# A change to a kernel

A Trainium2 kernel in raw Bass. Each change is traced through the code before it is run; then its result is given, and at the end why.

## The inputs

From the reference program:

~~~python
D_MODEL = 1024
BATCH = 1
SEQ = 1024
DEPTH = 1
HEAD_DIM = 64
QBLK = 128
RMS_EPS = 1e-6
NEG = -1e30
FORCE = 1e30
A_HEADS = 4
A_QK = HEAD_DIM // 2
A_V = HEAD_DIM
B_HEADS = 4
B_KV = 2
B_WINDOW = 128
C_HEADS = 8
C_KV = 2
CMP_LEN = 32
CMP_STRIDE = 16
CMP_HID = 128
SLC_LEN = 64
SLC_TOPN = 8
SLC_QBLK = 64
C_WINDOW = 512
A_W = A_HEADS * A_V
B_W = B_HEADS * HEAD_DIM
C_W = C_HEADS * HEAD_DIM
D_MIX = A_W + B_W + C_W
KV_B = B_KV * HEAD_DIM
KV_C = C_KV * HEAD_DIM
N_GATES = 3 * C_HEADS
SPLIT_SIZES = (A_W, A_W, A_W, A_W, B_W, KV_B, KV_B, B_W, C_W, KV_C, KV_C, KV_C, KV_C, KV_C, KV_C, N_GATES, C_W)
IN_COLS = 4 * A_W + 2 * B_W + 2 * KV_B + 2 * C_W + 6 * KV_C + N_GATES
kernel_name = 'hybrid_diffattn_swa_nsa_parallel_heads'
_drawn_inputs = setup_inputs
def setup_inputs(seed: int = 0) -> dict:
    key = jax.random.key(seed)
    ks = jax.random.split(key, 17)
    f32 = jnp.float32
    nrm = lambda k, shape, sc: jax.random.normal(k, shape, dtype=f32) * sc
    return {
        'x': nrm(ks[0], (BATCH, SEQ, D_MODEL), 1.0),
        'norm_w': 1.0 + nrm(ks[1], (DEPTH, D_MODEL), 0.02),
        'w_in': nrm(ks[2], (DEPTH, D_MODEL, IN_COLS), D_MODEL ** -0.5),
        'w_out': nrm(ks[3], (DEPTH, D_MIX, D_MODEL), D_MIX ** -0.5),
        'diff_lq1': nrm(ks[4], (DEPTH, A_QK), 0.1),
        'diff_lk1': nrm(ks[5], (DEPTH, A_QK), 0.1),
        'diff_lq2': nrm(ks[6], (DEPTH, A_QK), 0.1),
        'diff_lk2': nrm(ks[7], (DEPTH, A_QK), 0.1),
        'diff_subln': 1.0 + nrm(ks[8], (DEPTH, A_V), 0.02),
        'sinks': nrm(ks[9], (DEPTH, B_HEADS), 1.0),
        'cmp_pe_k': nrm(ks[10], (DEPTH, CMP_LEN, HEAD_DIM), 0.1),
        'cmp_pe_v': nrm(ks[11], (DEPTH, CMP_LEN, HEAD_DIM), 0.1),
        'cmp_wk1': nrm(ks[12], (DEPTH, CMP_LEN * HEAD_DIM, CMP_HID), (CMP_LEN * HEAD_DIM) ** -0.5),
        'cmp_wk2': nrm(ks[13], (DEPTH, CMP_HID, HEAD_DIM), CMP_HID ** -0.5),
        'cmp_wv1': nrm(ks[14], (DEPTH, CMP_LEN * HEAD_DIM, CMP_HID), (CMP_LEN * HEAD_DIM) ** -0.5),
        'cmp_wv2': nrm(ks[15], (DEPTH, CMP_HID, HEAD_DIM), CMP_HID ** -0.5),
        'final_norm': 1.0 + nrm(ks[16], (D_MODEL,), 0.02),
    }
def setup_inputs(seed=0):
    import zlib
    import numpy as np
    out = dict(_drawn_inputs(seed))
    spreads = {}
    factors = {'norm_w': 4.959,
     'diff_lq1': 4.69,
     'diff_lk1': 5.856,
     'diff_lq2': 8.0,
     'diff_lk2': 8.0,
     'diff_subln': 8.0,
     'sinks': 8.0,
     'cmp_pe_k': 8.0,
     'cmp_pe_v': 4.816,
     'cmp_wk1': 3.094,
     'cmp_wk2': 3.08,
     'final_norm': 2.86}
    for name, (base, spread) in spreads.items():
        noise = np.random.default_rng([zlib.crc32(name.encode()), seed]).standard_normal(out[name].shape)
        drawn = base * np.exp(spread * noise) if base else spread * noise
        out[name] = jnp.asarray(drawn.astype(out[name].dtype))
    for name, factor in factors.items():
        out[name] = (out[name] * factor).astype(out[name].dtype)
    return out
~~~

## The kernel

This version passes the check below. Parts that the changes do not touch are left out, as marked.

~~~python
from contextlib import ExitStack
import numpy as np
import concourse.bass as bass
from concourse import mybir
F32 = mybir.dt.float32
F32R = mybir.dt.float32r
F16 = mybir.dt.float16
BF16 = mybir.dt.bfloat16
I32 = mybir.dt.int32
ALU = mybir.AluOpType
ACT = mybir.ActivationFunctionType
AX = mybir.AxisListType
P = 128
D = 1024
S = 1024
KT = D // P
NT = S // P
HD = 64
# ... lines 19 to 23 left out
PSCALE = 2.0 ** 14
A_H, B_H, C_H, KV = 4, 4, 8, 2
RC = C_H // KV
LAM_INIT = 0.2
QT_ORDER = (7, 3, 6, 2, 5, 1, 4, 0)
CW = 640
BW = 256
NCMP = 63
SEL_T = 4
# ... lines 33 to 35 left out
KWKC, VC, QA, KA, QB, KBKS, QC, GATE = 0, 2, (3, 5), (4, 6), 7, 9, 11, 15
CHUNKS = 23
FIRST_OF = {"start": 0, "diff": 7, "swa": 16, "cmp": 18}
# ... lines 39 to 53 left out
    def link(self, ins):
        ins.then_inc(self.sem, 1)
        self.n += 1
        self.eng.wait_ge(self.sem, self.start + self.n)
# ... lines 58 to 62 left out
class FillSignals:
    def __init__(self, nc, ctx):
        def sem(name):
            return ctx.enter_context(nc.semaphore(name))
# ... lines 67 to 71 left out
class Seams:
    def __init__(self, nc, ctx):
        def sem(name):
            return ctx.enter_context(nc.semaphore(name))
# ... lines 76 to 82 left out
        self.n_scored, self.n_valued, self.n_headed = sem("n_scored"), sem("n_valued"), sem("n_headed")
        self.n_added, self.n_a_pool, self.w_loaded = sem("n_added"), sem("n_a_squared_then_normed"), sem("w_out_loaded")
class Filler:
    def __init__(self, nc, sig, ring, w_feat, xh, xl, banks, first, last, feat_dram, gate_dram):
        self.nc, self.ring, self.w, self.xh, self.xl, self.banks = nc, ring, w_feat, xh, xl, banks
        self.first, self.last, self.feat, self.gate = first, last, feat_dram, gate_dram
        self.halves = 2 * (last - first)
        self.sig, self.loads, self.splits, self.before, self.tanhs = sig, sig.loads, sig.splits, sig.halves, sig.tanhs
# ... lines 91 to 129 left out
        bank = self.banks[u % len(self.banks)]
# ... lines 131 to 142 left out
    def copy_out(self, act, u, scale=1.0):
# ... lines 144 to 147 left out
    def gate_tanh(self, act, u):
        act.wait_ge(self.sig.done, self.before + u + 1)
        act.wait_ge(self.sig.stored[u % 2], self.stores + 16 * (u // 2))
        self.nc.scalar.activation(self.ring.stage[:, u % 2, :], self.banks[u % len(self.banks)][:, :], ACT.Tanh,
                                  scale=0.5).then_inc(self.sig.tanh, 1)
# ... lines 153 to 168 left out
def start_phase(nc, sig, x, x_turned, norm_col, identity, w_val_a, w_val_b, w_feat, feat_dram, w1, w2k, w2v, pe_pairs, ident, xh, xl,
# ... lines 170 to 181 left out
    LAST = FIRST_OF["diff"]
# ... lines 183 to 187 left out
    with ExitStack() as ctx:
        def sb(name, shape):
            return ctx.enter_context(nc.sbuf_tensor(name, shape, F32))
        def sem(name):
            return ctx.enter_context(nc.semaphore(name))
# ... lines 193 to 206 left out
        tp = [ctx.enter_context(nc.psum_tensor(f"features{i}", [P, 512], F32)) for i in range(4)]
# ... lines 208 to 234 left out
        def turned(i):
# ... lines 236 to 326 left out
        def _(act):
# ... lines 328 to 368 left out
            def first_part(s, i):
# ... lines 370 to 372 left out
                for v, at, out in value_parts(s, i, 0):
                    nc.scalar.activation(out, by_head(nat[q % 4], at, out.shape[1]), ACT.Copy,
                                         scale=rv[:, i, v:v + 1]).then_inc(v_first, 1)
# ... lines 376 to 380 left out
            def evacuate_high(c):
                if c == SPLIT[0]:
                    act.wait_ge(consts_in, 16 * 9)
                for h in range(2):
                    act.wait_ge(f_done, 2 * c + h + 1)
                    act.wait_ge(f_out[h], 16 * c)
                    nc.scalar.activation(ring.stage[:, h, :].bitcast(F32R), tp[(2 * c + h) % 4][:, :], ACT.Copy,
                                         scale=qsc[:, 4 + QA.index(c):5 + QA.index(c)] if c in QA else 1.0).then_inc(part_high, 1)
# ... lines 389 to 452 left out
        def _(dve):
# ... lines 454 to 495 left out
            def evacuate_low(c):
                for h, copied in ((0, left), (1, right)):
# ... lines 498 to 500 left out
                    scale = qsc[:, 4 + QA.index(c):5 + QA.index(c)] if c in QA else 1.0
# ... lines 502 to 700 left out
def softmax_chunks(tiles_of_unit):
    runs = [chunks_of(t) for t in tiles_of_unit]
    before = [0]
    for r in runs:
        before.append(before[-1] + len(r))
    return runs, before
def transpose_run(pe, nc, dst, src, run, first, ident):
    for j, kt in enumerate(run):
        c = (kt - first) * P
        mm = nc.tensor.transpose(dst[:, j, :], src[:, c:c + P], ident[:, :])
    return mm
def values_run(nc, out, ph, pl, run, v_of_tile, opens, closes, parts=2):
    for j, kt in enumerate(run):
        v = v_of_tile(kt)
        for part in range(parts):
            nc.tensor.matmul(out, ph[:, j, :], v[:, part, :], start=(opens and j == 0 and part == 0), stop=False)
        for part in range(parts - 1):
            mm = nc.tensor.matmul(out, pl[:, j, :], v[:, part, :], start=False,
                                  stop=(closes and j == len(run) - 1 and part == parts - 2))
    return mm
# ... lines 721 to 727 left out
class SwaHead:
    LOADS = 1 + B_H // KV
    def __init__(self, nc, ctx, seam, stacks, tile, feat_dram):
# ... lines 731 to 736 left out
        self.high_made, self.ready = ctx.enter_context(nc.semaphore("b_stack_high")), seam.b_stack_ready
# ... lines 738 to 753 left out
    def high(self, act, j):
# ... lines 755 to 758 left out
        else:
            h = B_H // KV * c + i - 1
            self.nc.scalar.activation(self.qs[:, h, :], self.raw[:, i, :], ACT.Copy,
                                      scale=HD ** -0.5 / slope4(h)).then_inc(self.high_made, 1)
# ... lines 763 to 776 left out
def diff_phase(nc, sig, a_dram, feat_dram, gate_dram, w_feat, xh, xl, ring, stacks, va, ya, yr, ident, bias, bias_in, qsc,
               coef, a_stack_in, dist_swa, sinks, swa, seam, block):
    UN = A_H * NT
    tiles = [list(range(QT_ORDER[n % NT] + 1)) for n in range(UN)]
    runs, before = softmax_chunks(tiles)
    STACKED = 16 * 12
    PS, GS = 3, 4
    K = 3 * A_QK
    LEAD = 2
    with ExitStack() as ctx:
        def sb(name, shape, dt):
            return ctx.enter_context(nc.sbuf_tensor(name, shape, dt))
        def sem(name):
            return ctx.enter_context(nc.semaphore(name))
        qs, ks = stacks[0:K, 0:4, :], stacks[0:K, 4:8, :]
        pr = yr[:, 0:2 * PS, :]
        nmax = sb("a_negated_max", [P, 2 * PS], F32)
        sums = sb("a_sums", [P, 2 * PS], F32)
        pth = sb("a_probsT_high", [P, GS, 4, P], F16)
        ptl = sb("a_probsT_low", [P, GS, 4, P], F16)
# ... lines 797 to 799 left out
        tp = [ctx.enter_context(nc.psum_tensor(f"a_turned{i}", [P, 4, P], F32)) for i in range(2)]
        ov = ctx.enter_context(nc.psum_tensor("a_out", [P, 512], F32))
# ... lines 802 to 804 left out
        turned, t_high, t_low = sem("a_turned"), sem("a_turned_high"), sem("a_turned_low")
        valued, copied = seam.a_valued, seam.a_copied
# ... lines 807 to 842 left out
        def _(act):
# ... lines 844 to 849 left out
            def high_part(n):
                for r, run in enumerate(runs[n]):
# ... lines 852 to 856 left out
                    nc.scalar.activation(pth[:, g % GS, 0:k, :], tp[g % 2][:, 0:k, :], ACT.Copy,
                                         scale=PSCALE).then_inc(t_high, 1)
# ... lines 859 to 891 left out
        def _(dve):
            def add_bias(n, m):
# ... lines 894 to 902 left out
                nc.vector.tensor_tensor_reduce(out=pr[:, s, 0:w], in0=sc[m][:, at:at + w], in1=bias[:, S - w:S],
                                               scale=-slope4(h), scalar=BIG, op0=ALU.add, op1=ALU.min,
# ... lines 905 to 1002 left out
def swa_phase(nc, sig, feat_dram, gate_dram, w_feat, xh, xl, ring, stacks, vbs, vscale, yr, ident, lead, swa, seam, block):
    UN = B_H * NT
    RB = B_H // KV
    tiles = [list(range(max(n % NT - 1, 0), n % NT + 1)) for n in range(UN)]
    LOADS = swa.LOADS
    SS, TS, GS = 2, 2, 4
    HELD = lead.halves - 1
    yb = yr[:, 0:2, :].rearrange("p a n -> p (a n)").rearrange("p (t d) -> p t d", t=NT)
    with ExitStack() as ctx:
        def sb(name, shape, dt):
            return ctx.enter_context(nc.sbuf_tensor(name, shape, dt))
        def sem(name):
            return ctx.enter_context(nc.semaphore(name))
        qs, kh, kl, bias, nsink, sink = swa.qs, swa.kh, swa.kl, swa.bias, swa.nsink, swa.sink
        pr = sb("b_probs", [P, GS, BW], F32)
        pth = sb("b_probsT_high", [P, GS, 2, P], F16)
        ptl = sb("b_probsT_low", [P, GS, 2, P], F16)
# ... lines 1020 to 1023 left out
        tp = [ctx.enter_context(nc.psum_tensor(f"b_turned{i}", [P, 4, P], F32)) for i in range(TS)]
        ov = [ctx.enter_context(nc.psum_tensor(f"b_out{i}", [P, 512], F32)) for i in range(2)]
# ... lines 1026 to 1028 left out
        turned, t_high, t_low = sem("b_turned"), sem("b_turned_high"), sem("b_turned_low")
        valued, chain, headed = seam.b_valued, sem("b_chain"), seam.b_headed
# ... lines 1031 to 1056 left out
        def _(act):
# ... lines 1058 to 1066 left out
            def high_part(n):
# ... lines 1068 to 1071 left out
                nc.scalar.activation(pth[:, n % GS, 0:k, :], tp[n % TS][:, 0:k, :], ACT.Copy,
                                     scale=PSCALE).then_inc(t_high, 1)
# ... lines 1074 to 1088 left out
        def _(dve):
            ch = Chain(dve, chain)
            def add_bias(n):
# ... lines 1092 to 1096 left out
                nc.vector.tensor_tensor_reduce(out=pr[:, n % GS, 0:w], in0=sc[n % SS][:, 0:w], in1=bias[:, BW - w:BW],
                                               scale=-slope4(h), scalar=nsink[:, h:h + 1], op0=ALU.add, op1=ALU.min,
                                               accum_out=nmax[:, h, qt:qt + 1]).then_inc(biased, 1)
            def low_part(n):
                dve.wait_ge(t_high, n + 1)
                k = len(tiles[n])
                nc.vector.scalar_tensor_tensor(out=ptl[:, n % GS, 0:k, :], in0=tp[n % TS][:, 0:k, :], scalar=PSCALE,
                                               in1=pth[:, n % GS, 0:k, :], op0=ALU.mult,
                                               op1=ALU.subtract).then_inc(t_low, 1)
            def write_out(h):
# ... lines 1107 to 1111 left out
                dve.wait_ge(valued, NT * (h + 1))
                nc.vector.tensor_tensor(yb[:, :, HD * h:HD * (h + 1)],
                                        ov[h % 2][:, :].rearrange("p (q d) -> p q d", q=NT),
                                        s.unsqueeze(2).broadcast_to([P, NT, HD]), ALU.mult).then_inc(headed, 1)
# ... lines 1116 to 1137 left out
        def _(pe):
# ... lines 1139 to 1148 left out
            def turn(n):
                pe.wait_ge(exped, n + 1)
                if n >= TS:
                    pe.wait_ge(t_low, n + 1 - TS)
                transpose_run(pe, nc, tp[n % TS], pr[:, n % GS, :], tiles[n], tiles[n][0], ident).then_inc(turned, 1)
            def values(n):
                h, qt = n // NT, n % NT
                if qt == 0 and h >= 2:
                    pe.wait_ge(headed, h - 1)
                pe.wait_ge(t_low, n + 1)
                values_run(nc, ov[h % 2][:, HD * qt:HD * (qt + 1)], pth[:, n % GS], ptl[:, n % GS], tiles[n],
                           lambda kt: vbs[:, kt, h // RB, :, :], True, True).then_inc(valued, 1)
# ... lines 1161 to 1164 left out
            for n in range(UN):
                if n + 2 < UN:
                    scores(n + 2)
                if n == NT:
                    pe.wait_ge(sig.copied, fill.before)
# ... lines 1170 to 1175 left out
def cmp_phase(nc, sig, feat_dram, gate_dram, w_feat, xh, xl, ring, stacks, yr, ident, kch, kcl, vc3, vscale, glog, unsel,
# ... lines 1177 to 1182 left out
    with ExitStack() as ctx:
        def sb(name, shape, dt):
            return ctx.enter_context(nc.sbuf_tensor(name, shape, dt))
        def sem(name):
            return ctx.enter_context(nc.semaphore(name))
        bc = sb("s_bias_cmp", [P, NT * HD], F32)
        cp = sb("s_cmp_probs", [P, 2, NT * HD], F32)
        pth = sb("s_cmpT_high", [P, 2, 4, P], F16)
        ptl = sb("s_cmpT_low", [P, 2, 4, P], F16)
# ... lines 1192 to 1201 left out
        tp = [ctx.enter_context(nc.psum_tensor(f"s_cmp_turned{i}", [P, 4, P], F32)) for i in range(2)]
        ov = [ctx.enter_context(nc.psum_tensor(f"s_cmp_out{i}", [P, 512], F32)) for i in range(2)]
# ... lines 1204 to 1238 left out
        def _(act):
            def stack(j):
                act.wait_ge(raw_in[j % 2], 32 * (j // 2 + 1))
                if j == C_H:
                    act.wait_ge(sig.done, fill.before + fill.halves - 2)
                dst = qs[:, j, :] if j < C_H else khw
                nc.scalar.copy(dst, raw[:, j % 2, :]).then_inc(stack_high, 1)
            def c_exponential(h):
                act.wait_ge(c_shifted, h + 1)
                nc.scalar.activation(cp[:, h % 2, :], cp[:, h % 2, :], ACT.Exp, scale=slope8(h)).then_inc(c_exped, 1)
            def c_high_part(h):
# ... lines 1250 to 1252 left out
                nc.scalar.activation(pth[:, h % 2, :, :], tp[h % 2][:, :, :], ACT.Copy, scale=PSCALE).then_inc(c_high, 1)
            nc.scalar.activation(gate[:, :, :], glog[:, :, :], ACT.Exp, scale=-1.0).then_inc(gate_exp, 1)
# ... lines 1255 to 1273 left out
        def _(dve):
# ... lines 1275 to 1279 left out
            def over_blocks(v):
                return v.unsqueeze(2).broadcast_to([P, NT, HD])
            def shift(h):
# ... lines 1283 to 1289 left out
                nc.vector.tensor_tensor(x, x, over_blocks(cmax[:, h, :]), ALU.subtract).then_inc(c_shifted, 1)
            def norm(h):
# ... lines 1292 to 1296 left out
                nc.vector.tensor_tensor(x, x, over_blocks(csum[:, h, :]), ALU.mult).then_inc(c_normed, 1)
                dve.wait_ge(c_normed, h + 1)
                late = cp[:, h % 2, SEL_T * HD:NT * HD]
# ... lines 1300 to 1304 left out
            def c_low_part(h):
                dve.wait_ge(c_high, h + 1)
                nc.vector.scalar_tensor_tensor(out=ptl[:, h % 2, :, :], in0=tp[h % 2][:, :, :], scalar=PSCALE,
                                               in1=pth[:, h % 2, :, :], op0=ALU.mult, op1=ALU.subtract).then_inc(c_low, 1)
# ... lines 1309 to 1337 left out
            for br in (1, 2):
                ch.link(nc.vector.tensor_scalar(by_branch[:, :, br:br + 1], by_branch[:, :, br:br + 1],
                                                vscale[:, 1, br:br + 1], None, ALU.mult))
# ... lines 1341 to 1344 left out
            for h in range(C_H):
                if h + 1 < C_H:
# ... lines 1347 to 1356 left out
            c_low_part(C_H - 1)
            choose(1)
            c_write_out(C_H - 2)
            fill.gate_out(dve, LEAD + C_H - 1)
            c_write_out(C_H - 1)
        @block.gpsimd
        def _(pool):
            def stack(j):
                pool.wait_ge(stack_high, j + 1)
                if j < C_H:
                    low = qs[HD:P, j, :]
                    nc.gpsimd.tensor_tensor(low, raw[HD:P, j % 2, :], low.bitcast(F32), ALU.subtract).then_inc(q_ready, 1)
                else:
                    nc.gpsimd.tensor_tensor(klw, raw[:, j % 2, :], khw.bitcast(F32), ALU.subtract).then_inc(q_ready, 1)
# ... lines 1371 to 1375 left out
            for h in range(C_H):
                if h + 3 < C_H + 1:
# ... lines 1378 to 1381 left out
        def _(pe):
# ... lines 1383 to 1393 left out
            def c_turn(h):
# ... lines 1395 to 1397 left out
                for p in range(PAIRS):
                    mm = nc.tensor.transpose(tp[h % 2][:, p, :], cp[:, h % 2, P * p:P * (p + 1)], ident[:, :])
                mm.then_inc(c_turned, 1)
            def c_values(h):
# ... lines 1402 to 1404 left out
                for half in range(2):
                    for p in range(PAIRS):
                        part = slice(HD * half, HD * (half + 1))
                        mm = values_run(nc, ov[half][:, HD * p:HD * (p + 1)], pth[part, h % 2, p:p + 1, :],
                                        ptl[part, h % 2, p:p + 1, :], [0], lambda _: vc3[part, h // RC, :, :], True, True, 3)
                mm.then_inc(c_valued, 1)
            pe.wait_ge(sig.copied, fill.before - 1)
            fill.project(pe, 0, range(KT))
            c_scores(0)
            pe.wait_ge(sig.copied, fill.before)
# ... lines 1415 to 1417 left out
            for h in range(C_H):
                if h + 2 < C_H:
# ... lines 1420 to 1425 left out
            c_values(C_H - 1)
def nsa_phase(nc, feat_dram, gate_dram, stacks, vbs, vw, ya, yr, ident, vscale, glog, unsel, keys_high, keys_low, raw, wl, gates,
              lam_size, w_out, bf, bw, win_in, subln, sig, seam, block):
    HU = 2 * NT
    UN = C_H * HU
    tiles = []
# ... lines 1432 to 1440 stand in the diff
    MASK_COLS = [(0, 640), (640, 1408), (1408, 2304), (2304, 3328)]
    LAST = UN // NT - 1
    SPLIT_AT = (GU + 9, GU + 25, 6 * HU + 5)
    STACK_AT = {1: 1, 2: GU - NT + 2, 3: GU + 2}
    SQUARES_AT, SUMS_AT, RSTD_AT, NORM_AT = (7, 13), (12, 20), 24, (25, 29)
    MASK_AT = {qt: (i + i // 2, GU - NT + QT_ORDER.index(qt) + 3) for i, qt in enumerate(MASKED)}
    yc = yr[:, 2:6, :].rearrange("p a n -> p (a n)").rearrange("p (t d) -> p t d", t=NT)
    qs, gate = stacks, glog
    with ExitStack() as ctx:
        def sb(name, shape, dt):
            return ctx.enter_context(nc.sbuf_tensor(name, shape, dt))
        def sem(name):
            return ctx.enter_context(nc.semaphore(name))
        kh = [keys_high[:, 1, :], keys_high[:, 0, :]]
        kl = [keys_low[:, 1, :], keys_low[:, 0, :]]
        sub = sb("n_subln", [P, HD], F32)
        arms = sb("n_a_rstd", [P, NT * A_H], F32)
# ... lines 1458 to 1472 stand in the diff
        stack_high, k_ready = sem("n_stack_high"), sem("n_keys_ready")
        w_loaded, w_high, w_low = seam.w_loaded, sem("w_out_high"), sem("w_out_low")
        a_pool, a_vector = seam.n_a_pool, sem("n_a_sums_then_rstd")
        scored, biased, exped = seam.n_scored, sem("n_biased"), sem("n_exped")
        turned, t_high, t_low = sem("n_turned"), sem("n_turned_high"), sem("n_turned_low")
        valued, chain, headed, added = seam.n_valued, sem("n_chain"), seam.n_headed, seam.n_added
        inverted, gated, weighted = sem("n_sums_inverted"), sem("n_sums_gated"), sem("n_weighted")
        STORED = 16 * sig.stores
        def place(n):
            return n // HU, n % HU // NT, QT_ORDER[n % NT]
        def y_of(h):
            return yc[:, :, HD * h:HD * (h + 1)]
        def gate_of(h, br):
            return gate[:, :, 3 * h + br:3 * h + br + 1]
        def over_blocks(v):
            return v.unsqueeze(2).broadcast_to([P, NT, HD])
        @block.sync
        def _(sp):
            def load_stack(j):
                if j >= 3:
# ... lines 1493 to 1512 left out
        def _(act):
            def exponentials(n):
                w = len(tiles[n]) * P
                hb, qt = n // NT, QT_ORDER[n % NT]
                act.wait_ge(biased, n + 1)
# ... lines 1518 to 1533 stand in the diff
                if hb >= 2:
                    act.wait_ge(added, hb - 1)
                nc.scalar.copy(red[:, hb % 2, :, :], ov[hb % 2][:, :].rearrange("p (q d) -> p q d", q=NT)).then_inc(headed, 1)
            exponentials(0)
            for n in range(UN):
                if n + 1 < UN:
                    exponentials(n + 1)
                high_part(n)
                if n % NT == 2 and n > NT:
                    bring_out(n // NT - 1)
        @block.vector
        def _(dve):
            ch = Chain(dve, chain)
            def a_sums(half):
                dve.wait_ge(a_pool, half + 1)
                cut = slice(NT // 2 * A_H * half, NT // 2 * A_H * (half + 1))
                nc.vector.tensor_reduce(arms[:, cut], squares[:, :].rearrange("p (h d) -> p h d", d=HD), AX.X,
# ... lines 1551 to 1560 left out
            def add_bias(n):
                w = len(tiles[n]) * P
                at = score_layout(len(tiles[n]))[0]
                h, br, qt = place(n)
# ... lines 1565 to 1571 stand in the diff
                    dve.wait_ge(masked, SEL_T * (h // RC) + MASKED.index(qt) + 1)
                    b = mb[:, MASK_COLS[qt - SEL_T][0]:MASK_COLS[qt - SEL_T][1]]
                nc.vector.tensor_tensor_reduce(out=pr[:, n % PS, 0:w], in0=sc[n % 2][:, at:at + w], in1=b,
# ... lines 1575 to 1587 stand in the diff
                nc.vector.reciprocal(s, s).then_inc(inverted, 1)
            def write_last():
                h, br = LAST // 2, LAST % 2
                s, last, out = sums[:, LAST % 4, :], red[:, LAST % 2, :, :], y_of(h)
# ... lines 1592 to 1598 stand in the diff
            add_bias(0)
            add_bias(1)
            ch.link(nc.vector.tensor_scalar(small[:, 0:1], lam_size[:, :], 1.0 / PSCALE, vscale[:, 1, 0:1], ALU.mult, ALU.mult))
            ch.link(nc.vector.tensor_tensor(small[:, 1:2], small[:, 0:1], small[:, 0:1], ALU.mult))
            ch.link(nc.vector.tensor_scalar(small[:, 1:2], small[:, 1:2], 1.0 / HD, None, ALU.mult))
            ch.link(nc.vector.tensor_scalar(small[:, 2:3], small[:, 0:1], 0.5 * (1.0 - LAM_INIT), None, ALU.mult))
            for n in range(UN):
                if n + AHEAD < UN:
# ... lines 1607 to 1614 left out
            invert_sums(LAST)
            write_last()
        @block.gpsimd
        def _(pool):
            by_head = ya[:, :, :].rearrange("p t (h d) -> p (t h) d", d=HD)
            def stack(j):
# ... lines 1621 to 1625 left out
                nc.gpsimd.tensor_tensor(kl[j % 2], raw[:, j % 2, :], kh[j % 2].bitcast(F32),
                                        ALU.subtract).then_inc(k_ready, 1)
# ... lines 1628 to 1652 left out
            def split(s):
# ... lines 1654 to 1658 left out
                nc.gpsimd.tensor_tensor(wl[:, 2 * s:2 * s + 2, :], raw[:, :, :], high.bitcast(F32),
                                        ALU.subtract).then_inc(w_low, 1)
            def weigh_and_add(hb):
                h, br = hb // 2, hb % 2
                s, part, out = sums[:, hb % 4, :], red[:, hb % 2, :, :], y_of(h)
                pool.wait_ge(inverted, hb + 1)
                nc.gpsimd.tensor_tensor(s.unsqueeze(2), s.unsqueeze(2), gate_of(h, 2 - br), ALU.mult).then_inc(gated, 1)
                pool.wait_ge(headed, hb + 1)
                pool.wait_ge(gated, hb + 1)
                nc.gpsimd.tensor_tensor(part, part, over_blocks(s), ALU.mult).then_inc(weighted, 1)
                pool.wait_ge(weighted, hb + 1)
                if hb >= 1:
                    pool.wait_ge(added, hb)
                nc.gpsimd.tensor_tensor(out, out, part, ALU.add).then_inc(added, 1)
            pool.wait_ge(sig.done, sig.halves)
            for n in range(UN):
# ... lines 1675 to 1693 left out
        def _(pe):
            def scores(n):
                h, br, qt = place(n)
                c = h // RC
                if n % GU in (0, NT):
                    if (c, br) != (0, 0):
                        pe.wait_ge(k_ready, 2 * c + br)
# ... lines 1701 to 1703 left out
                first = tiles[n][0]
                parts = [(sc[n % 2][:, at:at + w], slice(first * P + key, first * P + key + w))
                         for at, key, w in score_layout(max(len(tiles[n]), 2))[1]]
                for out, keys in parts:
                    nc.tensor.matmul(out, q, kh[br][:, keys], start=True, stop=False)
                    mm = nc.tensor.matmul(out, q, kl[br][:, keys], start=False, stop=True)
# ... lines 1710 to 1732 stand in the diff
            pe.wait_ge(seam.s_summed, C_H)
            pe.wait_ge(sig.copied, sig.halves)
            for n in range(UN):
                if n + AHEAD < UN:
                    scores(n + AHEAD)
                turn(n)
                if n >= 2:
                    values(n - 2)
            values(UN - 2)
            values(UN - 1)
def out_phase(nc, x, gate_dram, final_row, out, stored, stacks, ya, yr, ident, raw, wl, gates, seam, block):
    GS, XS = 2, len(stored)
    W_LOADED, BRANCHES = 16 * (2 + KT // 2), 2 * C_H
    yb = yr[:, 0:2, :].rearrange("p a n -> p (a n)").rearrange("p (t d) -> p t d", t=NT)
    yc = yr[:, 2:6, :].rearrange("p a n -> p (a n)").rearrange("p (t d) -> p t d", t=NT)
    with ExitStack() as ctx:
        def sb(name, shape, dt):
            return ctx.enter_context(nc.sbuf_tensor(name, shape, dt))
        def sem(name):
            return ctx.enter_context(nc.semaphore(name))
# ... lines 1753 to 1762 left out
        tp = [ctx.enter_context(nc.psum_tensor(f"o_turned{i}", [P, 4, P], F32)) for i in range(4)]
        acc = [ctx.enter_context(nc.psum_tensor(f"o_acc{i}", [P, 512], F32)) for i in range(4)]
# ... lines 1765 to 1769 left out
        turned, gated, high, low = sem("o_turned"), sem("o_gated"), sem("o_high"), sem("o_low")
        done, added, squares, normed = sem("o_done"), sem("o_added"), sem("o_squares_then_roots"), sem("o_normed")
        @block.sync
        def _(sp):
            def load_gates(i):
                sp.wait_ge(gated, 2 * (i + 1 - GS))
                sp.dma_start(gates[:, i % GS, :, :],
                             gate_dram[:, :, i * P:(i + 1) * P].rearrange("k p n -> p k n")).then_inc(g_in[i % GS], 16)
            def load_x(i):
                if i >= XS:
                    sp.wait_ge(stored[i % XS], 16 * (i // XS))
                sp.dma_start(res[:, i % XS, :], x[i * P:(i + 1) * P, :]).then_inc(x_in[i % XS], 16)
            sp.wait_ge(seam.n_headed, BRANCHES)
            load_x(0)
            load_x(1)
            sp.dma_start(fn[:, :], final_row.partition_broadcast(P)).then_inc(rows_in, 16)
            for i in range(NT):
                if i + GS < NT:
                    load_gates(i + GS)
# ... lines 1789 to 1795 left out
        def _(act):
            def high_part(i):
                if i >= 2:
                    act.wait_ge(done, 2 * i - 2)
                for h in range(2):
                    act.wait_ge(gated, 2 * i + h + 1)
                    nc.scalar.copy(yh[:, i % 2, 4 * h:4 * h + 4, :], yg[:, i % 2, 4 * h:4 * h + 4, :]).then_inc(high, 1)
            def square(i):
# ... lines 1804 to 1809 left out
                nc.scalar.activation(rs[:, i:i + 1], ss[:, i:i + 1], ACT.Sqrt, scale=1.0 / D, bias=epsc[:, 0:1]).then_inc(squares, 1)
            act.wait_ge(seam.w_loaded, W_LOADED)
            act.wait_ge(seam.n_scored, 2 * C_H * NT)
            nc.scalar.copy(wh[:, KT - 2:KT, :], raw[:, :, :]).then_inc(w_high, 1)
# ... lines 1814 to 1819 left out
        def _(dve):
            sc = Chain(dve, chain)
            nc.vector.memset(epsc[:, :], EPS).then_inc(eps_set, 1)
            def gate(i):
                if i >= GS:
                    dve.wait_ge(g_in[i % GS], 16 * (i // GS))
                for h in range(2):
                    dve.wait_ge(turned, 2 * i + h + 1)
# ... lines 1828 to 1830 left out
                    nc.vector.tensor_tensor(yg[:, i % 2, ks, :], tp[(2 * i + h) % 4][:, :, :], gates[:, i % GS, ks, :],
                                            ALU.mult).then_inc(gated, 1)
            def low_part(i):
                for h in range(2):
                    dve.wait_ge(high, 2 * i + h + 1)
                    ks = slice(4 * h, 4 * h + 4)
                    nc.vector.tensor_tensor(yl[:, i % 2, ks, :], yg[:, i % 2, ks, :], yh[:, i % 2, ks, :].bitcast(F32),
                                            ALU.subtract).then_inc(low, 1)
# ... lines 1839 to 1846 left out
            def normalise(i):
                dve.wait_ge(squares, 2 * i + 2)
                sc.link(nc.vector.reciprocal(rs[:, i:i + 1], rs[:, i:i + 1]))
                nc.vector.scalar_tensor_tensor(out=res[:, i % XS, :], in0=res[:, i % XS, :], scalar=rs[:, i:i + 1],
                                               in1=fn[:, :], op0=ALU.mult, op1=ALU.mult).then_inc(normed, 1)
            dve.wait_ge(seam.w_loaded, W_LOADED)
            dve.wait_ge(seam.n_headed, BRANCHES)
            gate(0)
            low_part(0)
            dve.wait_ge(w_high, 1)
            nc.vector.tensor_tensor(wl[:, KT - 2:KT, :], raw[:, :, :], wh[:, KT - 2:KT, :].bitcast(F32),
                                    ALU.subtract).then_inc(w_low, 1)
            dve.wait_ge(rows_in, 16)
# ... lines 1860 to 1865 left out
        def _(pool):
            pool.wait_ge(low, 2)
            for i in range(1, NT):
                for h in range(2):
                    pool.wait_ge(high, 2 * i + h + 1)
                    ks = slice(4 * h, 4 * h + 4)
                    nc.gpsimd.tensor_tensor(yl[:, i % 2, ks, :], yg[:, i % 2, ks, :], yh[:, i % 2, ks, :].bitcast(F32),
                                            ALU.subtract).then_inc(low, 1)
        @block.tensor
        def _(pe):
# ... lines 1876 to 1881 left out
            def turn(i):
                for h in range(2):
                    if i >= 2:
                        pe.wait_ge(gated, 2 * i + h - 3)
                    for k in range(4):
                        if (i, h, k) == (0, 1, 3):
                            pe.wait_ge(seam.n_added, BRANCHES - 1)
                            pe.wait_ge(seam.n_headed, BRANCHES)
                        mm = nc.tensor.transpose(tp[(2 * i + h) % 4][:, k, :], branch(i, 4 * h + k), ident[:, :])
                    mm.then_inc(turned, 1)
            def project_first():
                for h in range(2):
                    cols = slice(512 * h, 512 * h + 512)
                    pe.wait_ge(high, 1)
# ... lines 1896 to 1917 left out
            pe.wait_ge(seam.n_added, BRANCHES - 4)
# ... lines 1919 to 1928 left out
def decoder_trunk(nc, x, x_turned, norm_col, w_feat, w_val_a, w_val_b, w_out, lams, subln, sinks, pe_pairs, cmp_w1, cmp_w2k, cmp_w2v, final_row,
# ... lines 1930 to 1933 left out
    with ExitStack() as ctx:
        def sb(name, shape, dt, scope=ctx):
            return scope.enter_context(nc.sbuf_tensor(name, shape, dt))
        ident = sb("identity", [P, P], F32)
        glog = sb("gate_logits", [P, NT, 3 * C_H], F32)
# ... lines 1939 to 1945 left out
        seam = Seams(nc, ctx)
# ... lines 1947 to 1952 left out
        vbs = sb("values_b_and_selected", [P, NT, 2 * KV, 2, HD], F16)
        vw = sb("values_window", [P, NT, KV, 2, HD], F16)
# ... lines 1955 to 1958 left out
        with ExitStack() as projected:
# ... lines 1960 to 1965 left out
            with ExitStack() as first:
                va = sb("values_a", [P, NT, A_H, 2, HD], F16, first)
                qsc = sb("query_scale", [P, 6], F32, first)
                lam_in = sb("a_lam_vectors", [P, 4, A_QK], F32, first)
                lam = sb("a_lam", [P, 8], F32, first)
                a_stack_in = [first.enter_context(nc.semaphore(f"a_stacks_in{i}")) for i in range(2)]
                start_phase(nc, sig, x, x_turned, norm_col, identity, w_val_a, w_val_b, w_feat, feat_dram, cmp_w1, cmp_w2k, cmp_w2v,
                            pe_pairs, ident, xh, xl, ring, stacks, ya, yr, va, vbs, vw, vscale, glog, kch, kcl, vc3, full_bias, full_in,
                            dist_full, query_scale, qsc, lams, lam_in, lam, lam_size, a_dram, a_stack_in, wr, seam, block)
                lead = diff_phase(nc, sig, a_dram, feat_dram, gate_dram, w_feat, xh, xl, ring, stacks, va, ya, yr, ident, full_bias, full_in,
                                  qsc, lam[:, 6:8], a_stack_in, dist_swa, sinks, swa, seam, block)
            swa_phase(nc, sig, feat_dram, gate_dram, w_feat, xh, xl, ring, stacks, vbs, vscale, yr, ident, lead, swa, seam, block)
            cmp_phase(nc, sig, feat_dram, gate_dram, w_feat, xh, xl, ring, stacks, yr, ident, kch, kcl, vc3, vscale, glog, unsel,
# ... lines 1979 to 1982 left out
        nsa_phase(nc, feat_dram, gate_dram, stacks, vbs, vw, ya, yr, ident, vscale, glog, unsel, keys_high, keys_low, raw, wl, gates,
                  lam_size, w_out, full_bias, win_bias, win_in, subln, sig, seam, block)
        out_phase(nc, x, gate_dram, final_row, out, out_stored, stacks, ya, yr, ident, raw, wl, gates, seam, block)
def _columns():
    r = np.arange
    qa, ka, va, ga, qb, kb, vb, gb = 0, 256, 512, 768, 1024, 1280, 1408, 1536
    qc, kc, vc, ks, vs, kw, vw, gl, gc = 1792, 2304, 2432, 2560, 2688, 2816, 2944, 3072, 3096
# ... lines 1990 to 1998 left out
def _constants():
# ... lines 2000 to 2013 left out
    scale = np.stack([HD ** -0.5 * np.where(np.arange(P) < HD, 1 / slope8(2 * c), 1 / slope8(2 * c + 1)) for c in range(4)]
# ... lines 2015 to 2052 left out
~~~

## The check

Each version is built for the chip and then run in the instruction-level simulator with its race detector on. The run must end, and the outputs must be finite and agree with the reference within bounds. A version can fail by a data race, a semaphore race, a deadlock, NaN or inf, wrong values, a read of memory that it has not written, or a refusal by the build. The simulator fills memory that was never written with NaN and refuses most reads of bytes that still belong to an earlier tile. The race detector takes semaphore waits and drains, with what follows from them, as order. Queue order serves between TensorE's matmuls and transposes, except in the row-tile case below; on another engine it does not order a compute instruction's write after an earlier compute instruction's read, whatever the distance. It also counts as data races, when nothing orders them, two engines on one PSUM bank and 32-partition quadrant, reads included; two matmuls from different row tiles of one tiling mode into one bank and quadrant; and two Pool instructions in which different Q7 cores both read or both write the same 16 partitions, the cores being counted from each operand's start partition. A wait on an engine's compute instruction covers its earlier compute instructions. Most reads of SBUF or PSUM bytes last written under another tensor's name are refused, padding included.

## Change 1, to the kernel above

~~~diff
--- before.py
+++ after.py
@@ -1432,9 +1432,8 @@
     for n in range(UN):
         qt = QT_ORDER[n % NT]
         tiles.append(list(range(max(qt - 4, 0), qt + 1)) if n % HU < NT else list(range(qt + 1)))
-    runs, before = softmax_chunks(tiles)
     AHEAD = 2
-    PS, TS, GS = 4, 3, 6
+    PS, TS, GS = 4, 2, 3
     GU = RC * HU
     SLABS = 3
     MASKED = [qt for qt in QT_ORDER if qt >= SEL_T]
@@ -1458,15 +1457,15 @@
         guess = sb("n_a_rsqrt", [P, 2, NT * A_H], F32)
         small = sb("n_a_small", [P, 4], F32)
         mb = sb("n_bias_chosen", [P, MASK_COLS[-1][1]], F32)
-        pth = sb("n_probsT_high", [P, GS, 4, P], F16)
+        pth = sb("n_probsT_high", [P, GS, NT, P], F16)
         red = sb("n_out", [P, 2, NT, HD], F32)
         squares = sb("n_a_squares", [P, S], F32)
         pr = sb("n_probs", [P, PS, S], F32)
-        ptl = sb("n_probsT_low", [P, GS, 4, P], F16)
+        ptl = sb("n_probsT_low", [P, GS, NT, P], F16)
         nmax = sb("n_negated_max", [P, 4, NT], F32)
         sums = sb("n_sums", [P, 4, NT], F32)
         sc = [ctx.enter_context(nc.psum_tensor(f"n_scores{i}", [P, (2 - i) * 512], F32)) for i in range(2)]
-        tp = [ctx.enter_context(nc.psum_tensor(f"n_turned{i}", [P, 4, P], F32)) for i in range(TS)]
+        tp = [ctx.enter_context(nc.psum_tensor(f"n_turned{i}", [P, (2 - i) * 4, P], F32)) for i in range(TS)]
         ov = [ctx.enter_context(nc.psum_tensor(f"n_outp{i}", [P, 512], F32)) for i in range(2)]
         raw_in = [sem(f"n_raw_in{i}") for i in range(2)]
         consts_in, masked = sem("n_consts_in"), sem("n_bias_masked")
@@ -1518,16 +1517,14 @@
                 nc.scalar.activation(pr[:, n % PS, 0:w], pr[:, n % PS, 0:w], ACT.Exp, scale=-1.0,
                                      bias=nmax[:, hb % 4, qt:qt + 1], accum_out=sums[:, hb % 4, qt:qt + 1]).then_inc(exped, 1)
             def high_part(n):
-                for i, run in enumerate(runs[n]):
-                    g = before[n] + i
-                    act.wait_ge(turned, g + 1)
-                    if g >= GS:
-                        act.wait_ge(valued, g + 1 - GS)
-                    k = len(run)
-                    nc.scalar.activation(pth[:, g % GS, 0:k, :], tp[g % TS][:, 0:k, :], ACT.Copy,
-                                         scale=PSCALE).then_inc(t_high, 1)
+                act.wait_ge(turned, n + 1)
+                if n >= GS:
+                    act.wait_ge(valued, n + 1 - GS)
+                k = len(tiles[n])
+                nc.scalar.activation(pth[:, n % GS, 0:k, :], tp[n % TS][:, 0:k, :], ACT.Copy,
+                                     scale=PSCALE).then_inc(t_high, 1)
             def bring_out(hb):
-                act.wait_ge(valued, before[NT * (hb + 1)])
+                act.wait_ge(valued, NT * (hb + 1))
                 if hb == 0:
                     for i in range(2):
                         act.wait_ge(sig.stored[i], STORED)
@@ -1565,7 +1562,7 @@
                 if n == 0:
                     dve.wait_ge(win_in, 16)
                 if n >= PS:
-                    dve.wait_ge(turned, before[n + 1 - PS])
+                    dve.wait_ge(turned, n + 1 - PS)
                 dve.wait_ge(scored, n + 1)
                 b = bw[:, CW - w:CW] if br == 0 else bf[:, S - w:S]
                 if br == 1 and qt >= SEL_T:
@@ -1575,13 +1572,10 @@
                                                scale=-slope8(h), scalar=BIG, op0=ALU.add, op1=ALU.min,
                                                accum_out=nmax[:, n // NT % 4, qt:qt + 1]).then_inc(biased, 1)
             def low_part(n):
-                for i, run in enumerate(runs[n]):
-                    g = before[n] + i
-                    dve.wait_ge(t_high, g + 1)
-                    k = len(run)
-                    nc.vector.scalar_tensor_tensor(out=ptl[:, g % GS, 0:k, :], in0=tp[g % TS][:, 0:k, :], scalar=PSCALE,
-                                                   in1=pth[:, g % GS, 0:k, :], op0=ALU.mult,
-                                                   op1=ALU.subtract).then_inc(t_low, 1)
+                dve.wait_ge(t_high, n + 1)
+                k = len(tiles[n])
+                nc.vector.scalar_tensor_tensor(out=ptl[:, n % GS, 0:k, :], in0=tp[n % TS][:, 0:k, :], scalar=PSCALE,
+                                               in1=pth[:, n % GS, 0:k, :], op0=ALU.mult, op1=ALU.subtract).then_inc(t_low, 1)
             def invert_sums(hb):
                 s = sums[:, hb % 4, :]
                 dve.wait_ge(exped, NT * (hb + 1))
@@ -1592,7 +1586,7 @@
                 dve.wait_ge(inverted, LAST + 1)
                 ch.link(nc.vector.tensor_tensor(s.unsqueeze(2), s.unsqueeze(2), gate_of(h, 2 - br), ALU.mult))
                 dve.wait_ge(added, LAST)
-                dve.wait_ge(valued, before[NT * (LAST + 1)])
+                dve.wait_ge(valued, UN)
                 ch.link(nc.vector.tensor_tensor(last, ov[LAST % 2][:, :].rearrange("p (q d) -> p q d", q=NT), over_blocks(s),
                                                 ALU.mult))
                 nc.vector.tensor_tensor(out, out, last, ALU.add).then_inc(headed, 1)
@@ -1710,23 +1704,19 @@
                 mm.then_inc(scored, 1)
             def turn(n):
                 pe.wait_ge(exped, n + 1)
-                for i, run in enumerate(runs[n]):
-                    g = before[n] + i
-                    if g >= TS:
-                        pe.wait_ge(t_low, g + 1 - TS)
-                    transpose_run(pe, nc, tp[g % TS], pr[:, n % PS, :], run, tiles[n][0], ident).then_inc(turned, 1)
+                if n >= TS:
+                    pe.wait_ge(t_low, n + 1 - TS)
+                transpose_run(pe, nc, tp[n % TS], pr[:, n % PS, :], tiles[n], tiles[n][0], ident).then_inc(turned, 1)
             def values(n):
                 h, br, qt = place(n)
                 hb = n // NT
                 g_of = h // RC
                 if n % NT == 0 and hb >= 2:
                     pe.wait_ge(headed, hb - 1)
-                for i, run in enumerate(runs[n]):
-                    g = before[n] + i
-                    pe.wait_ge(t_low, g + 1)
-                    values_run(nc, ov[hb % 2][:, HD * qt:HD * (qt + 1)], pth[:, g % GS], ptl[:, g % GS], run,
-                               lambda kt: vbs[:, kt, KV + g_of, :, :] if br == 1 else vw[:, kt, g_of, :, :],
-                               i == 0, i == len(runs[n]) - 1).then_inc(valued, 1)
+                pe.wait_ge(t_low, n + 1)
+                values_run(nc, ov[hb % 2][:, HD * qt:HD * (qt + 1)], pth[:, n % GS], ptl[:, n % GS], tiles[n],
+                           lambda kt: vbs[:, kt, KV + g_of, :, :] if br == 1 else vw[:, kt, g_of, :, :],
+                           True, True).then_inc(valued, 1)
             pe.wait_ge(seam.s_q_ready, C_H + 1)
             scores(0)
             scores(1)
~~~

### Trace

1. Hunks, in order, all in `nsa_phase`.
- a. `runs, before` removed; `TS` 3→2, `GS` 6→3.
- b. `pth`, `ptl` become `[P, 3, 8, 128]` F16; `tp[i]` becomes `[P, (2 - i) * 4, P]` F32 in PSUM.
- c. `high_part`: one activation per unit from `tp[n % TS]` into `pth[:, n % GS]`; waits on `turned`, `valued`; increments `t_high`. `bring_out` waits `valued >= NT * (hb + 1)`.
- d. `add_bias`: waits `turned >= n + 1 - PS`.
- e. `low_part`: one instruction per unit; waits `t_high`, increments `t_low`.
- f. `write_last`: waits `valued >= UN`.
- g. `turn` and `values`: one run per unit; waits on `t_low`; increments `turned`, `valued`; `opens` and `closes` both True.

2. PSUM space. `tp[0]` is `[128, 8, 128]` F32, 4096 bytes per partition, 2 banks. `tp[1]` is `[128, 4, 128]`, 2048 bytes, 1 bank. `sc` takes 2 + 1 banks, `ov` takes 1 + 1. The sum is 3 + 3 + 2 = 8. Before the change `tp` held three single banks, so the total was 8 as well. The Trainium skill, page "PSUM — Partial Sum Buffer", gives 8 banks of 2 KiB per partition. It fits exactly.

3. SBUF space. `pth` was 6 × 4 × 128 × 2 = 6144 bytes per partition and is now 3 × 8 × 128 × 2 = 6144 bytes. The same holds for `ptl`. No growth.

4. Does every odd unit fit the 4 tile slots of `tp[1]`? `n % TS` equals the parity of `n % NT`, since NT = 8. With `QT_ORDER = (7, 3, 6, 2, 5, 1, 4, 0)`, even positions give qt = 7, 6, 5, 4 and odd positions give qt = 3, 2, 1, 0.
- Window branch (`n % HU < NT`): n = 0, qt 7, tiles 3..7, k = 5, into `tp[0]`. n = 1, qt 3, tiles 0..3, k = 4, into `tp[1]`. n = 6, qt 4, tiles 0..4, k = 5. n = 7, qt 0, k = 1.
- Full branch: n = 8, qt 7, k = 8, into `tp[0]`, which holds 8. n = 9, qt 3, k = 4, into `tp[1]`. n = 14, qt 4, k = 5. n = 127, qt 0, k = 1.
The largest k is 8 on even units and 4 on odd units. `pth[:, n % 3, 0:k, :]` has room for 8. Source columns in `transpose_run` are `c = (kt - first) * P`, at most 896 + 128 = 1024 = S. All accesses stay in bounds.

5. Operand legality. Each transpose writes `dst[:, j, :]`, 128 F32 columns at byte offset 512·j; j = 0..3 lie in the first bank, j = 4..7 in the second, so none crosses a bank. The activation and the `scalar_tensor_tensor` now read up to 1024 F32 elements across two banks. The Trainium skill, page "Advanced Engine Details and Errata", states that trn2 can read several PSUM banks in one instruction. The printed `add_bias` reads `sc[n % 2][:, at:at + w]` with w up to 1024 in the same manner. The vector instruction has one PSUM input (`in0`); `in1` and `out` are SBUF. This assumes `tp[0]` starts on a bank boundary, which follows when every PSUM tensor before it is a whole number of banks, as step 2 shows for those in this phase.

6. Counts. UN = 8 × 16 = 128. Each of `turned`, `t_high`, `t_low`, `valued` now rises once per unit, from one engine, ending at 128. `LAST = 128 // 8 - 1 = 15`; the old `before[NT * 16]` was the count of all runs, and its new equal is `UN` = 128. `valued` is `seam.n_valued`, from the `seam` object that the phases share. No printed line of `out_phase` waits on it; whether a left-out line does is not shown. `before` and `runs` have no remaining use in the printed lines of this phase.

7. `tp` write, then reads. `turn(n)` increments `turned` on its last transpose. The Trainium skill, page "TensorE: Matmul & The Clock Gate", states that matmuls start and end in program order, so that increment covers all k transposes. `high_part(n)` waits `turned >= n + 1`. `low_part(n)` waits `t_high >= n + 1`, so the vector read of `tp[n % 2]` follows the scalar read, and the two engines are never on the same banks together.

8. `tp` reuse. Can `turn(n)` overwrite `tp[n % 2]` while unit n − 2 is being read? `pe.wait_ge(t_low, n + 1 - TS)`: n = 2 waits for 1, which is `low_part(0)` complete; n = 9 waits for 8, `low_part(7)`; n = 127 waits for 126, `low_part(125)`. Each is unit n − 2, and its `low_part` itself followed `high_part` of that unit through `t_high`. Both readers are covered. While the scalar engine reads `tp[1]` for unit 1, TensorE may write `tp[0]` for unit 2, which lies in other banks.

9. `pth` and `ptl` reuse. `high_part(n)` waits `valued >= n + 1 - GS`: n = 3 waits for 1, `values(0)` complete, the reader of slot 0. n = 64 waits for 62, `values(61)`; 64 % 3 = 61 % 3 = 1. The vector read of `pth` in `low_part(n − 3)` precedes `values(n − 3)` through `pe.wait_ge(t_low, n + 1)`. `low_part(n)` writes `ptl[:, n % 3]` after `t_high >= n + 1`, and that increment came after the `valued` wait. `values(n)` reads `ph[:, j, :]` and `pl[:, j, :]` for j < k only, exactly the tiles written for that unit.

10. `pr` reuse. `add_bias(n)` writes `pr[:, n % 4]` after `turned >= n − 3`: n = 4 waits for 1, `turn(0)`, the last reader of slot 0. `turn(0)` followed `exponentials(0)` through `exped`. Ordered.

11. Deadlock? TensorE order is `scores(n + 2)`, `turn(n)`, `values(n − 2)`. `high_part(n)` needs `turn(n)` and `values(n − 3)`; the latter was issued in trip n − 1, ahead of `turn(n)`. `turn(n)` needs `low_part(n − 2)`, and `values(n − 2)` in the same trip needs the same count, `t_low >= n − 1`. The passing code's `values(n − 2)` already required all of `low_part(n − 2)` in that trip, so the only shift is that the wait now stands ahead of `turn(n)`. A cycle needs `low_part(n − 2)` to sit behind something waiting for `turn(n)`. The vector loop issues under `n + AHEAD < UN`, and `add_bias(m)` needs only `turn(m − 4)`; so only `add_bias(n + 4)` or later would block it. The rest of that loop (lines 1607 to 1614) is left out. In the old code `turn(8)`, with two runs and TS = 3, already waited for the last run of unit 6 and so had this same requirement; the unchanged vector order meets it. `bring_out(0)` at n = 10 needs `valued >= 8`, `values(7)`, issued in trip 9. At the end, `values(126)` and `values(127)` need `t_low` 127 and 128, and `high_part(127)` needs `valued >= 125`, issued in trip 126. No cycle appears.

12. Accumulation in `ov`. `start` is set at j = 0, part = 0 and `stop` at j = k − 1 on the `pl` matmul. One group per unit in columns `HD * qt`, finished before the next unit's group opens in that bank, so a later `start` clears bits of finished groups only. The matmul sequence equals the old runs joined end to end; values are unchanged. `headed >= hb − 1` still guards `ov[hb % 2]`, and `bring_out` reads only after all eight units of `hb` are done.

13. Weighing. No fault follows from the printed lines. The riskiest new access is the write into the smaller `tp[1]` and its reuse every second unit; `QT_ORDER` keeps odd units at four tiles or fewer, and `pe.wait_ge(t_low, n + 1 - TS)` orders the reuse. The open point is an unseen wait on `seam.n_valued` in left-out lines. The forecast is a pass.

Verdict before the run: it passes the check (chance of passing: 82 in 100).

### Result

The version passed the check. It also gave the right result on a Trainium2 chip.

## Why change 1 passed

A near version failed with a data race:

~~~text
PsumBankConflict: PSUM bank conflict (core 0): Activation READ(n_outp) and the earlier PE WRITE(n_outp) both use PSUM bank 7, partitions 0-31, and nothing orders them: the earlier instruction is PE instruction #3122 and engine Activation is only synchronized with PE instructions through #3098.
Prior Instruction I-8013 :  PE Matmult out=[dt.float32@n_outp_set+64:[[512, 128], [1, 64]]] in=[dt.float16@values_window_set+256:[[2048, 128], [1, 64]], dt.float16@n_probsT_low_set+2176:[[3072, 128], [1, 128]]] start_tensor_calc=False stop_tensor_calc=True tile_size=(128, 128) tile_position=(0, 0)  update:S[n_valued]++1
[cut]
~~~

From that version to this one (the hunks that bear on the fault; 6 others are left out):

~~~diff
--- before.py
+++ after.py
@@ -1466,6 +1466,6 @@
         sums = sb("n_sums", [P, 4, NT], F32)
         sc = [ctx.enter_context(nc.psum_tensor(f"n_scores{i}", [P, (2 - i) * 512], F32)) for i in range(2)]
-        tp = [ctx.enter_context(nc.psum_tensor(f"n_turned{i}", [P, NT, P], F32)) for i in range(TS)]
-        ov = ctx.enter_context(nc.psum_tensor("n_outp", [P, 512], F32))
+        tp = [ctx.enter_context(nc.psum_tensor(f"n_turned{i}", [P, (2 - i) * 4, P], F32)) for i in range(TS)]
+        ov = [ctx.enter_context(nc.psum_tensor(f"n_outp{i}", [P, 512], F32)) for i in range(2)]
         raw_in = [sem(f"n_raw_in{i}") for i in range(2)]
         consts_in, masked = sem("n_consts_in"), sem("n_bias_masked")
@@ -1484,7 +1484,4 @@
         def gate_of(h, br):
             return gate[:, :, 3 * h + br:3 * h + br + 1]
-        def tiles_of(t, late):
-            first = 0 if late else 2
-            return t.rearrange("p (a q) d -> p a q d", a=2)[:, :, first:first + 2, :]
         def over_blocks(v):
             return v.unsqueeze(2).broadcast_to([P, NT, HD])
@@ -1527,13 +1524,12 @@
                 nc.scalar.activation(pth[:, n % GS, 0:k, :], tp[n % TS][:, 0:k, :], ACT.Copy,
                                      scale=PSCALE).then_inc(t_high, 1)
-            def bring_out(hb, late):
-                act.wait_ge(valued, NT * hb + NT // 2 * (1 + late))
-                if hb == 0 and not late:
+            def bring_out(hb):
+                act.wait_ge(valued, NT * (hb + 1))
+                if hb == 0:
                     for i in range(2):
                         act.wait_ge(sig.stored[i], STORED)
                 if hb >= 2:
                     act.wait_ge(added, hb - 1)
-                nc.scalar.copy(tiles_of(red[:, hb % 2, :, :], late),
-                               tiles_of(ov[:, :].rearrange("p (q d) -> p q d", q=NT), late)).then_inc(headed, 1)
+                nc.scalar.copy(red[:, hb % 2, :, :], ov[hb % 2][:, :].rearrange("p (q d) -> p q d", q=NT)).then_inc(headed, 1)
             exponentials(0)
             for n in range(UN):
@@ -1541,8 +1537,6 @@
                     exponentials(n + 1)
                 high_part(n)
-                if n % NT == 6 and n // NT < LAST:
-                    bring_out(n // NT, 0)
                 if n % NT == 2 and n > NT:
-                    bring_out(n // NT - 1, 1)
+                    bring_out(n // NT - 1)
         @block.vector
         def _(dve):
@@ -1718,8 +1712,8 @@
                 hb = n // NT
                 g_of = h // RC
-                if n % (NT // 2) == 0 and hb >= 1:
-                    pe.wait_ge(headed, 2 * hb - 1 + (n % NT) // (NT // 2))
+                if n % NT == 0 and hb >= 2:
+                    pe.wait_ge(headed, hb - 1)
                 pe.wait_ge(t_low, n + 1)
-                values_run(nc, ov[:, HD * qt:HD * (qt + 1)], pth[:, n % GS], ptl[:, n % GS], tiles[n],
+                values_run(nc, ov[hb % 2][:, HD * qt:HD * (qt + 1)], pth[:, n % GS], ptl[:, n % GS], tiles[n],
                            lambda kt: vbs[:, kt, KV + g_of, :, :] if br == 1 else vw[:, kt, g_of, :, :],
                            True, True).then_inc(valued, 1)
~~~

Transposing a whole unit needs up to 8 tile slots, two PSUM banks, while `sc` takes 3 of the 8 banks. The shape `[P, (2 - i) * 4, P]` gives `tp` 2 + 1 banks and leaves two for `ov`. This fits because odd positions of `QT_ORDER` hold qt 3, 2, 1, 0, at most 4 tiles. `bring_out(hb)` reads `ov[hb % 2]` after `valued >= NT * (hb + 1)` while TensorE fills the other bank, and `pe.wait_ge(headed, hb - 1)` holds back the next write into the bank read.

The near version used `[P, NT, P]` twice, 4 banks, leaving one `n_outp`. Its early `bring_out` waited for `valued >= NT * hb + 4` and copied tiles 2, 3, 6, 7 while later units were written. I-8013 writes `n_outp_set+64` (qt 1) from `n_probsT_low_set+2176` (slot 2, j = 1) and `values_window`: likely the last matmul of `values(5)`, against `bring_out(0, 0)`, which waited for 4. The columns are disjoint, but the bank is shared.

The rule stands on the PSUM page cited in step 2, and the message agrees: two engines on one bank and quadrant collide even at different addresses, with wrong data on trn2. The near version on a chip: not run.

The trace in hindsight. Steps 2, 4 and 12 decided it: 8 banks, at most 4 tiles on odd units, and the `valued` and `headed` waits on `ov`. Step 13 ranked `tp[1]` riskiest; the near version broke on `ov`.

Step 11 is false in "`add_bias(m)` needs only `turn(m − 4)`" and "only `add_bias(n + 4)` or later would block it". `add_bias(m)` also waits `scored >= m + 1`, and `scores(n + 3)` is issued behind `turn(n)`, so blocking starts at `add_bias(n + 3)`.

Step 11 rested on the left-out vector loop and on the unprinted `chunks_of`; step 6 rested on unseen waits on `seam.n_valued`. The run ended, which settles both doubts.

To carry over. When a change widens a PSUM tile in a phase that uses all 8 banks, recount the banks and check that every buffer read by ScalarE or VectorE while TensorE keeps writing still has a bank of its own. Waits that separate columns inside one bank do not prevent a collision.
